# A change to a kernel

A Trainium2 kernel in Tile. Each change is traced through the code before it is run; then its result is given, and at the end why.

## The inputs

From the reference program:

~~~python
D_MODEL = 1024
BATCH = 1
SEQ = 512
DEPTH = 2
CHUNK = 64
Q_BLOCK = 128
N_EVEN = (DEPTH + 1) // 2
N_ODD = DEPTH // 2
DN_ALPHA = (2.0 * DEPTH) ** 0.25
DN_BETA = (8.0 * DEPTH) ** -0.25
LN_EPS = 1e-5
RMS_EPS = 1e-6
GLA_HEADS = 4
GLA_DK = 64
GLA_DV = 128
GLA_GATE_RANK = 16
GLA_TAU = 16.0
GLA_QK = GLA_HEADS * GLA_DK
GLA_V = GLA_HEADS * GLA_DV
GLA_SPLITS = (GLA_QK, GLA_QK, GLA_V, GLA_V, GLA_GATE_RANK)
GLA_IN = sum(GLA_SPLITS)
GLA_OFFSETS = tuple(int(o) for o in np.cumsum(GLA_SPLITS)[:-1])
RW_HEADS = 8
RW_N = 64
RW_W = RW_HEADS * RW_N
RW_DECAY_RANK = 64
RW_A_RANK = 64
RW_GATE_RANK = 160
RW_GN_EPS = 64e-5
RW_SPLITS = (RW_W, RW_W, RW_W, RW_DECAY_RANK, RW_A_RANK, RW_GATE_RANK)
RW_IN = sum(RW_SPLITS)
RW_OFFSETS = tuple(int(o) for o in np.cumsum(RW_SPLITS)[:-1])
EVEN_IN = GLA_IN + RW_IN
EVEN_MIX = GLA_V + RW_W
MLA_HEADS = 16
MLA_NOPE = 64
MLA_ROPE = 32
MLA_V = 64
MLA_Q_RANK = 768
MLA_KV_RANK = 256
MLA_MIX = MLA_HEADS * MLA_V
~~~

The reference program's inputs, by name, type and shape:

~~~text
x: float32 [1, 512, 1024]
positions: int32 [1, 512]
even_w_in: float32 [1, 1024, 3376]
gla_gate_w2: float32 [1, 16, 256]
gla_gate_b: float32 [1, 256]
gla_norm_g: float32 [1, 128]
rwkv_mu: float32 [1, 1824]
rwkv_w0: float32 [1, 512]
rwkv_w2: float32 [1, 64, 512]
rwkv_a0: float32 [1, 512]
rwkv_a2: float32 [1, 64, 512]
rwkv_g2: float32 [1, 160, 512]
rwkv_k_k: float32 [1, 512]
rwkv_k_a: float32 [1, 512]
rwkv_r_k: float32 [1, 8, 64]
rwkv_ln_g: float32 [1, 512]
rwkv_ln_b: float32 [1, 512]
even_w_out: float32 [1, 1024, 1024]
mla_w_in: float32 [1, 1024, 1056]
mla_q_norm_g: float32 [1, 768]
mla_w_q_b: float32 [1, 768, 1536]
mla_kv_norm_g: float32 [1, 256]
mla_w_kv_b: float32 [1, 256, 2048]
mla_w_out: float32 [1, 1024, 1024]
ffn_w_gate_up: float32 [2, 1024, 5632]
ffn_w_down: float32 [2, 2816, 1024]
ln_g: float32 [2, 2, 1024]
ln_b: float32 [2, 2, 1024]
~~~

## The kernel

This version passes the check below. Parts that the changes do not touch are left out, as marked.

~~~python
import math
import numpy as np
import concourse.bass as bass
import concourse.tile as tile
from concourse import mybir
F32 = mybir.dt.float32
F32R = mybir.dt.float32r
I32 = mybir.dt.int32
U32 = mybir.dt.uint32
AF = mybir.ActivationFunctionType
ALU = mybir.AluOpType
AX = mybir.AxisListType
PSUM = bass.MemoryType.PSUM
P = 128
S = 512
D = 1024
NK = D // P
CH = 64
# ... lines 19 to 28 left out
WID = [512, 512, 512, 512, 384, 384]
GROUPS = [(sum(WID[:j]), n) for j, n in enumerate(WID)]
class Cols:
    def __init__(self):
        self.off, self.parts, self.n = {}, [], 0
    def add(self, name, a):
        a = np.asarray(a)
        if a.ndim == 1:
            a = a.reshape(-1, P).T
        assert a.shape[0] == P, (name, a.shape)
        self.off[name] = (self.n, a.shape[1])
        self.parts.append(a)
        self.n += a.shape[1]
    def array(self):
        return np.ascontiguousarray(np.concatenate(self.parts, axis=1).astype(np.float32, copy=False))
def make_consts():
    c = Cols()
    p = np.arange(P)
    c.add("ident", np.eye(P))
# ... lines 48 to 66 left out
    tiles = [list(range(wl, wl + 64)) + list(range(al, al + 64)),
             list(range(gl, gl + 128)),
             list(range(gl + 128, gl + 160)) + list(range(glr, glr + 16))]
# ... lines 70 to 80 left out
def wblocks(w, tiles, width):
    K = w.shape[0]
    out = np.zeros((len(tiles), P, K // P, width), w.dtype)
    for i, cols in enumerate(tiles):
# ... lines 85 to 89 left out
def layout(inp):
    g = {k: np.asarray(v) for k, v in inp.items()}
    A = {}
    x = g["x"][0]
    A["x"] = np.ascontiguousarray(x)
    A["xT"] = np.ascontiguousarray(x.T)
    A["pos"] = np.ascontiguousarray(g["positions"])
    we = g["even_w_in"][0]
    A["w_even"] = wblocks(we, even_cols(), P)
    A["w_eo"] = kblocks(g["even_w_out"][0])
    A["w_mo"] = kblocks(g["mla_w_out"][0])
    rng = lambda a, n=P: list(range(a, a + n))
    for i in range(2):
        gu = g["ffn_w_gate_up"][i]
        for j, (c, n) in enumerate(GROUPS):
            b = np.stack([gu[:, c:c + n], gu[:, HID + c:HID + c + n]], axis=1)
            A[f"w_gu{i}{j}"] = np.ascontiguousarray(b.reshape(NK, P, 2 * n))
        A[f"w_dn{i}"] = kblocks(g["ffn_w_down"][i])
    wi = g["mla_w_in"][0]
    A["w_mi"] = wblocks(wi, [rng(QR), rng(QR + P)] + [rng(P * j) for j in range(6)], P)
    A["w_kpe"] = wblocks(wi, [rng(QR + KVR, 32)], 32)
# ... lines 111 to 113 left out
    A["w_q"] = wblocks(wq, nope + pe, P)
# ... lines 115 to 117 left out
    A["w_k"] = wblocks(wkv, [kn[256 * r:256 * r + 256] for r in range(4)], 256)
    A["w_v"] = np.ascontiguousarray(wkv[:, vv].reshape(2, P, 1024))
    t = np.arange(S)[None, :] // CH - 2 * np.arange(4)[:, None]
    A["bar"] = np.stack([(t == 0) * 1.0, (t == 1) * -1e30]).astype(np.float32)
    A["lng"] = np.ascontiguousarray(g["ln_g"].reshape(4, D))
    A["lnb"] = np.ascontiguousarray(g["ln_b"].reshape(4, D))
# ... lines 124 to 129 left out
    A["w_sm"] = sm
# ... lines 131 to 142 left out
    v.add("lnp", np.full((P, 1), 8 * math.log(2.0), np.float32))
# ... lines 144 to 147 left out
    A["vecs"] = v
    return A
class Ctx:
    @classmethod
    def of(cls, **k):
        c = cls()
        c.__dict__.update(k)
        return c
def gemm3(nc, out, wh, wl, xh, xl, first, last):
    nc.tensor.matmul(out, lhsT=wh, rhs=xh, start=first, stop=False)
    nc.tensor.matmul(out, lhsT=wh, rhs=xl, start=False, stop=False)
    nc.tensor.matmul(out, lhsT=wl, rhs=xh, start=False, stop=last)
def split(nc, h, l, src, eng=None):
    c = nc.scalar.copy(h, src)
    (eng or nc.vector).tensor_tensor(l, in0=src, in1=h, op=ALU.subtract)
    return c
def load_w(g, src, n, pool=None, eng=None):
# ... lines 165 to 167 left out
    nc.sync.dma_start(w[:, :n], src)
    h = pool.tile([P, 1024], F32R, tag="wh", name="wh", bufs=2)
    l = pool.tile([P, 1024], F32R, tag="wl", name="wl", bufs=2)
    split(nc, h[:, :n], l[:, :n], w[:, :n], eng)
    return h, l
def half_w(g, src, tag=None):
    nc = g.nc
    w = g.tp.tile([P, 512], F32, tag="w", name="w", bufs=3)
    h, l = (g.T(tag, n, dt=F32R) if tag else g.tp.tile([P, 512], F32R, tag=n, name=n, bufs=3) for n in ("wh", "wl"))
    nc.sync.dma_start(w, src)
    nc.scalar.copy(h, w)
    nc.gpsimd.tensor_tensor(l, in0=w, in1=h, op=ALU.subtract)
# ... lines 180 to 182 left out
def even_mixer(g, xh, xl, big, big2):
    nc = g.nc
    C, V = g.C, g.V
    tp = g.tp
    def T(tag, name, shape=(P, S), dt=F32):
        n = int(np.prod(shape[1:]))
        t = tp.tile([P, S], dt, tag=tag, name=name, bufs=g.slots[tag])[:, :n]
        if len(shape) == 3:
            t = t.rearrange("p (a b) -> p a b", b=shape[2])
        elif len(shape) == 4:
            t = t.rearrange("p (a b c) -> p a b c", b=shape[2], c=shape[3])
        return t
    def small(tag, shape, bufs=2):
        return tp.tile(list(shape), F32, tag=tag, name=tag, bufs=bufs)
    def ps(tag, n=""):
        return g.pp.tile([P, S], F32, tag=tag, name=f"ps_{tag[0]}{n}", bufs=g.banks[tag])
    g.T, g.small, g.ps = T, small, ps
    g.cb = ['c0', 'c1', 'c2', 'c2']
    def proj(i):
        ws = [half_w(g, g.I["w_even"][i][:, 512 * q:512 * q + 512]) for q in range(2)]
        o = ps("g")
        for k in range(NK):
            h, l = ws[k // 4]
            ks = slice(k % 4 * P, k % 4 * P + P)
            gemm3(nc, o, h[:, ks], l[:, ks], xh[:, k], xl[:, k], k == 0, k == NK - 1)
# ... lines 208 to 213 left out
    g.acc = [big[:, 3072:3584], big[:, 3584:4096]]
# ... lines 215 to 217 left out
    def load_x(k):
        t = T("S0", "xt")
        nc.sync.dma_start(t, g.I["xT"][k * P:(k + 1) * P, :])
        split(nc, xh[:, k], xl[:, k], t)
    def load_first(j, half):
        w, h, l = T("L", "fw"), T("S1", "fwh", dt=F32R), T("S2", "fwl", dt=F32R)
        nc.sync.dma_start(w, g.I["w_even"][j][:, half * 512:half * 512 + 512])
        split(nc, h, l, w)
        fw[j, half] = h, l
    first = [ps("g"), ps("g"), ps("c0")]
    for half in range(2):
# ... lines 229 to 232 left out
        for k in range(4 * half, 4 * half + 4):
            for j in range(3):
                h, l = fw[j, half]
                ks = slice(k % 4 * P, k % 4 * P + P)
                gemm3(nc, first[j], h[:, ks], l[:, ks], xh[:, k], xl[:, k], k == 0, k == NK - 1)
    g.load_consts()
    nc.sync.dma_start(wsm, g.I["w_sm"])
# ... lines 240 to 245 left out
    shift(first[0], *mu("mu_wa"), wa)
    nc.scalar.activation(wa[:64], wa[:64], AF.Tanh)
    g.sg = big2[:, 0, :S]
    shift(first[1], *mu("mu_g"), g.sg)
    nc.scalar.activation(g.sg, g.sg, AF.Sigmoid)
    o = first[2]
    g.sg2 = big2[:, 0, S:]
    nc.scalar.copy(g.sg2[32:48], o[32:48])
# ... lines 254 to 273 left out
    st = [Ctx() for i in range(4)]
    g.slow = 2.5
    def rproj(i):
        e = st[i]
        e.sw, e.av = sw[i], av[i]
        e.kT, e.rT, e.vT = T(f"S{i % 3}", "kT"), T(f"S{i % 3}", "rT"), T("E", "vT")
        for j, (t, n) in enumerate(((e.kT, "mu_k"), (e.rT, "mu_r"), (e.vT, "mu_v"))):
# ... lines 281 to 288 left out
    def gemms():
        yield 0
        for o in "0 1 2 k 3 v g".split():
# ... lines 292 to 320 left out
    def w_out():
        while not {"proj", "o0", "o1"} <= done:
            yield 1
        w = g.I["w_eo"]
        acc = [ps(t) for t in ("g", "g", "c1", "c1")]
        def part(t, k, wt, first, last):
            ts_ = slice(t * P, t * P + P)
            gemm3(nc, acc[t], xh[:, k, ts_], xl[:, k, ts_], *wt, k == first, k == last)
        def half(n, kb, tag=None):
            return [half_w(g, w[n, kb][:, 512 * q:512 * q + 512], tag) for q in range(2)]
        for kb in (2, 3, 0, 1):
            ws = half(0, kb)
            for q in range(2):
                k = 2 * kb + q
                while (f"o{k - 4}" if k > 3 else "oa") not in done:
                    yield 1
                split(nc, xh[:, k], xl[:, k], st[k - 4].out if k > 3 else g.oa[k])
# ... lines 338 to 341 left out
        nc.scalar.dma_start(x, g.I["x"].rearrange("(t p) d -> p t d", p=P))
        bs = g.cp.tile([P, 4, 2, 6], F32, tag="bs", name="bs", bufs=2)
        for t in range(4):
            residual(nc, x[:, t], acc[t], bs[:, t], 0)
        acc = [ps(t) for t in ("c0", "c0", "c2", "l")]
        norm = Norm(g, 0, x, bs)
        ws = {2 * kb + q: w for kb in (2, 3, 0, 1) for q, w in enumerate(half(1, kb, "S1" if kb > 1 else "S2"))}
        for t in range(4):
            for k in (4, 5, 6, 7, 0, 1, 2, 3):
                part(t, k, ws[k], 4, 3)
            residual(nc, x[:, t], acc[t], bs[:, t], 1)
            norm.scale(t)
            if t < 2:
                norm.turn(t, "g")
# ... lines 356 to 362 left out
def behind(g, ins, first):
    g.tc.add_manual_dep(ins.ins, first.ins.name, mybir.DependencyInfo(mybir.DependencyClass.NoSync, mybir.DependencyReason.DATA),
# ... lines 365 to 370 left out
    at = [0.0] * len(streams)
    mult = [1, 0.9, 0.7, 0.8, 1.5, 0.7, 1.6, 1]
    live = set(range(len(streams)))
# ... lines 374 to 388 left out
def rwkv_prep(g, e, i):
    nc = g.nc
    C, V, T, ps = g.C, g.V, g.T, g.ps
# ... lines 392 to 395 left out
    nc.vector.tensor_tensor(Wm, in0=cs, in1=e.sw, op=ALU.subtract)
# ... lines 397 to 406 left out
    nc.tensor.matmul(pss, lhsT=C("ones64"), rhs=sq, start=True, stop=True)
# ... lines 408 to 412 left out
    e.AR = AR = g.tp.tile([P, 2, S], F32, tag="AR", name="AR", bufs=2)
# ... lines 414 to 425 left out
    def tr(src):
        o = ps(g.cb[i], i)
        for j in range(4):
            nc.tensor.transpose(out=o[:, j * P:(j + 1) * P], in_=src[:, j * P:(j + 1) * P], identity=C("ident"))
        return o
    M = {}
    for src, n in ((Bt, "b"), (Kt, "k")):
        ma, mr = T(f"S{i % 3}", "Ma" + n, (P, 8, CH)), T(f"S{i % 3}", "Mr" + n, (P, 8, CH))
        def masked(h, ov):
            nc.vector.tensor_tensor(ma[:, 4 * h:4 * h + 4], in0=ov[:, :, 0], in1=bc(C("mS")[:, :CH].unsqueeze(1), [P, 4, CH]), op=ALU.mult)
            nc.vector.tensor_tensor(mr[:, 4 * h:4 * h + 4], in0=ov[:, :, 1], in1=bc(C("mS")[:, CH:].unsqueeze(1), [P, 4, CH]), op=ALU.mult)
        o = {}
        for hh in halves(g, i):
            o.update((h, ps(g.cb[i], i)) for h in hh)
            for c in range(NCH):
                for h in hh:
                    hs, cs_ = slice(64 * h, 64 * h + 64), slice(64 * (c % 2), 64 * (c % 2) + 64)
                    nc.tensor.matmul(o[h][cs_, (c // 2) * P:(c // 2 + 1) * P], lhsT=src[hs, c * CH:(c + 1) * CH],
# ... lines 444 to 447 left out
        if n == "b":
            tm = ss.rearrange("p (u t) -> p u t", t=CH)
            nc.vector.tensor_tensor(tm, in0=ma, in1=bc(C("m16").unsqueeze(1), [P, 8, CH]), op=ALU.mult)
# ... lines 451 to 462 left out
    nc.vector.tensor_tensor(e.Vt.rearrange("p (u v) -> p u v", v=CH), in0=ov, in1=bc(mn.unsqueeze(2), [P, 8, CH]), op=ALU.subtract)
    nc.scalar.copy(e.Btt, tr(Bt))
    nc.scalar.copy(e.Ktt, tr(Kt))
# ... lines 466 to 469 left out
    nc.tensor.matmul(pb, lhsT=C("ones64"), rhs=bq, start=True, stop=True)
# ... lines 471 to 480 left out
    for h in range(2):
        nc.scalar.copy(e.AM[h][:, :, 1, :], o.rearrange("p (h j v) -> p h j v", h=2, v=CH)[:, h])
    yield 2
def halves(g, i):
    return ((0, 1),) if g.banks[g.cb[i]] > 1 else ((0,), (1,))
# ... lines 486 to 489 left out
def bounce_in(g, src, dst):
    nc = g.nc
    d = g.dp.tile([8, 16, 8, 16], F32, tag="di", name="di", bufs=2)
    nc.sync.dma_start(d.rearrange("q r u t -> (q r) (u t)"), src.rearrange("p u t -> p (u t)"))
    for q in range(8):
        nc.sync.dma_start(dst[8 * q:8 * q + 8], d[q].transpose([1, 0, 2]))
def bounce_out(g, src, dst):
    nc = g.nc
    d = g.dp.tile([8, 8, 16, 16], F32, tag="do", name="do", bufs=4)
    nc.sync.dma_start(d.rearrange("q u r t -> (q u) (r t)"), src.rearrange("p r t -> p (r t)"))
    for q in range(8):
        nc.sync.dma_start(dst[16 * q:16 * q + 16], d[q].transpose([1, 0, 2]))
def rwkv_chunks(g, e, i):
    nc = g.nc
    C, T, ps, small, M = g.C, g.T, g.ps, g.small, e.M
# ... lines 505 to 520 left out
    m16 = bc(C("m16").rearrange("p (b t) -> p b t", t=16).unsqueeze(1), [P, 8, 4, 16])
    for d, s in ((D, Dc), (Dt, Dct)):
        nc.vector.tensor_tensor(d.rearrange("p u (b t) -> p u b t", t=16), in0=bc(s.unsqueeze(2), [P, 8, 4, 16]), in1=m16, op=ALU.mult)
    def off(nm):
        nc.vector.tensor_tensor(No, in0=M["ab"], in1=bc(C(nm).unsqueeze(1), [P, 8, CH]), op=ALU.mult)
# ... lines 526 to 532 left out
    nc.scalar.copy(W, prod(No, D))
# ... lines 534 to 539 left out
    nc.scalar.copy(W, prod(No, D))
# ... lines 541 to 544 left out
    for h in range(2):
# ... lines 546 to 551 left out
        nc.scalar.copy(x.rearrange("p j a n -> p (j a n)"), o)
# ... lines 553 to 574 left out
    def state_finish(par, ov, sel):
        nc.vector.tensor_tensor(sel(GT), in0=ov[:, :, 0, :], in1=bc(C("eye64").unsqueeze(1), [P, 4, CH]), op=ALU.add)
# ... lines 577 to 582 left out
    def out_finish(par, ov, sel):
        nc.vector.tensor_tensor(sel(RR), in0=ov[:, :, 0, :],
                                in1=e.R.rearrange("p (j q n) -> p j q n", q=2, n=CH)[:, :, par, :], op=ALU.add)
        nc.scalar.copy(sel(e.Y), ov[:, :, 1, :])
# ... lines 587 to 606 left out
def rwkv_out(g, e, i):
    nc = g.nc
    C, V, T, ps = g.C, g.V, g.T, g.ps
# ... lines 610 to 613 left out
    nc.tensor.matmul(pv, lhsT=C("ones64"), rhs=sq, start=True, stop=True)
# ... lines 615 to 635 left out
def gla_begin(g, pz):
    nc = g.nc
    V, T = g.V, g.T
    L = [Ctx(), Ctx()]
    for i, e in enumerate(L):
# ... lines 641 to 645 left out
        nc.vector.scalar_tensor_tensor(z, in0=z, scalar=0.0, in1=m, op0=ALU.min, op1=ALU.subtract)
# ... lines 647 to 651 left out
def gla_projections(g, L, proj, done):
    nc = g.nc
    T = g.T
    g.v, g.gate = [], []
    def keys():
        for i, e in enumerate(L):
# ... lines 658 to 660 left out
            nc.scalar.copy(e.k, proj(16 + 2 * i))
            yield 5 * g.slow
        done.add("gk")
    def plain(dst, c, name):
        for i in range(4):
            t = T("L" if name == "gv" else "S1", name)
            nc.scalar.copy(t, proj(c + i))
# ... lines 668 to 671 left out
def gla_scores(g, L):
    nc = g.nc
    C, T, ps = g.C, g.T, g.ps
    acc = [a.rearrange("p (c t) -> p c t", t=CH) for a in g.acc]
    for a in acc:
        nc.gpsimd.memset(a, 0.0)
    for n, m in enumerate((0, 32, 16, 8, 4, 2, 1)):
        msk = bc((C("eye64") if m == 0 else C(f"lv{m}")).unsqueeze(1), [P, NCH, CH]).bitcast(U32)
        for i, e in enumerate(L):
            if m == 0:
                ql, kl = e.q, e.k
            else:
# ... lines 684 to 688 left out
                nc.vector.tensor_tensor(dd[:, :, 1], in0=b3[:, :, 1], in1=ref, op=ALU.subtract)
                nc.vector.tensor_tensor(dd[:, :, 0], in0=ref, in1=b3[:, :, 0], op=ALU.subtract)
# ... lines 691 to 700 left out
            nc.vector.copy_predicated(cols(acc[i]), cols(msk), cols(o.rearrange("p (c t) -> p c t", t=CH)))
            yield 2.5
def gla_states(g, L):
    nc = g.nc
    C, T, ps = g.C, g.T, g.ps
# ... lines 706 to 708 left out
    def turn(h, o, i, one):
        if h:
            nc.tensor.transpose(out=o, in_=i, identity=one)
        else:
            nc.tensor.matmul(o, lhsT=i, rhs=one, start=True, stop=True)
    for i, e in enumerate(L):
        ke = T("v", "ke")
        nc.vector.tensor_tensor(ch(ke), in0=bc(ch(e.b)[:, :, CH - 1:CH], [P, NCH, CH]), in1=ch(e.b), op=ALU.subtract)
# ... lines 717 to 719 left out
        for c in range(NCH):
            for h in range(2):
                turn(h, p[hs[1 - h], c * CH:(c + 1) * CH], ke[hs[h], c * CH:(c + 1) * CH], C("ident")[hs[h], hs[h]])
        kt = T("v", "kt", (P, NCH, CH))
        nc.scalar.copy(kt.rearrange("p c t -> p (c t)"), p)
# ... lines 725 to 727 left out
        for r in range(2):
            p = ps("l")
            for j in range(4):
                for h in range(2):
                    turn(h, p[hs[1 - h], j * P:(j + 1) * P], g.v[2 * i + h][:, (4 * r + j) * CH:(4 * r + j + 1) * CH], C("ident"))
            for h in range(2):
                (nc.vector.tensor_copy if h else nc.scalar.copy)(SV[h][r][hs[1 - h]], p[hs[1 - h]].rearrange("p (c v) -> p c v", v=P))
            yield 3
        for r in range(2):
# ... lines 737 to 740 left out
            for c in range(4 * r, min(4 * r + 4, NCH - 1)):
                for h in range(2):
                    st, nx, kv = SV[h][r][hs[h], c % 4], SV[h][(c + 1) // 4][hs[h], (c + 1) % 4], o[hs[h], c % 4 * P:c % 4 * P + P]
                    if c == 0:
                        nc.gpsimd.memset(st, 0.0)
                        nc.scalar.copy(nx, kv)
# ... lines 747 to 751 left out
        for h in range(2):
# ... lines 753 to 755 left out
            nc.gpsimd.tensor_copy(qa[hs[1 - h]].rearrange("p c t -> p (c t)"), g.acc[i][hs[1 - h]])
        yield 2
def gla_silu(g):
    table(g, "natural_log_exp_and_others", [g.nc.scalar.activation(t, t, AF.Silu) for t in g.gate])
def gla_out(g, L):
    nc = g.nc
    C, V, T, ps = g.C, g.V, g.T, g.ps
# ... lines 763 to 765 left out
    for j in range(4):
# ... lines 767 to 773 left out
        nc.scalar.copy(o, p)
        nc.scalar.activation(sq, o, AF.Square)
        nc.vector.tensor_reduce(ms[:, 0, j], in_=hv(sq), axis=AX.X, op=ALU.add)
        yield 2
    g.oa = [T("L", "go") for hd in range(4)]
    nc.vector.tensor_scalar(ms[:, 0], in0=ms[:, 0], scalar1=1.0 / 128, scalar2=RMS_EPS, op0=ALU.mult, op1=ALU.add)
    rsqrt(g, ms[:, 1], ms[:, 0], ms[:, 2])
    for j in range(4):
        on = out[j]
        nc.vector.tensor_tensor(hv(on), in0=hv(on), in1=bc(ms[:, 1, j].unsqueeze(2), [P, 4, P]), op=ALU.mult)
        pt = ps("c2" if j % 2 else "l")
        for hd in range(4):
            nc.tensor.transpose(out=pt[:, hd * P:(hd + 1) * P], in_=on[:, hd * P:(hd + 1) * P], identity=C("ident"))
        ts_ = slice(j * P, j * P + P)
        for hd in range(4):
            nc.vector.scalar_tensor_tensor(g.oa[hd][:, ts_], in0=pt[:, hd * P:(hd + 1) * P], scalar=V("gla_g"), in1=g.gate[hd][:, ts_],
                                           op0=ALU.mult, op1=ALU.mult)
        yield 3
# ... lines 792 to 798 stand in the diff
    def step(self, ns):
        if self.gen is None:
            return
        self.credit += ns
        while self.credit > 0:
            try:
                self.credit -= next(self.gen)
            except StopIteration as e:
                self.gen, self.result = None, e.value
                return
    def finish(self):
        self.step(1e12)
        return self.result
def residual(nc, x, p, bs, n):
    y = x[:, n * 512:(n + 1) * 512]
    nc.vector.scalar_tensor_tensor(y, in0=y, scalar=ALPHA, in1=p, op0=ALU.mult, op1=ALU.add)
    nc.vector.bn_stats(bs[:, n], y)
class Norm:
    def __init__(self, g, li, xt, bs, final=None):
        self.g, self.xt, self.bs, self.final = g, xt, bs, final
        self.gb = g.cp.tile([P, 2, D], F32, tag="gb", name="gb")
        g.nc.sync.dma_start(self.gb[:, 0], g.I["lng"][li].partition_broadcast(P))
        g.nc.sync.dma_start(self.gb[:, 1], g.I["lnb"][li].partition_broadcast(P))
    def scale(self, t):
# ... lines 823 to 828 left out
        cols = [slice(512 * q, 512 * q + 512) for q in range(2)]
        for c in cols:
            y = self.xt[:, t, c]
            nc.vector.scalar_tensor_tensor(y, in0=y, scalar=mv[:, 0:1], in1=gb[:, 0, c], op0=ALU.subtract, op1=ALU.mult)
        nc.vector.reciprocal(rs, rs)
        for c in cols:
            y = self.xt[:, t, c]
            nc.vector.scalar_tensor_tensor(y, in0=y, scalar=rs, in1=gb[:, 1, c], op0=ALU.mult, op1=ALU.add)
            if self.final is not None:
                nc.sync.dma_start(self.final[t * P:(t + 1) * P, c], y)
    def turn(self, t, tag="s"):
        g, nc = self.g, self.g.nc
        for q in range(2):
            p = g.pp.tile([P, S], F32, tag=tag, name="ps_s", bufs=2)
            for j in range(4):
# ... lines 844 to 855 stand in the diff
    norm = Norm(g, li, xt, bs, final)
    for n in range(2):
        acc = [g.pp.tile([P, S], F32, tag="g", name="ps_g", bufs=4) for t in range(4)]
        def part(t, kb, a, hl):
            for q, (h, l) in enumerate(hl):
                k = 2 * kb + q
                ts_ = slice(t * P, t * P + P)
                gemm3(nc, acc[t], a[q][0][:, ts_], a[q][1][:, ts_], h, l, k == 0, k == nk - 1)
        def halves(h, l):
            return [(h[:, :512], l[:, :512]), (h[:, 512:], l[:, 512:])]
        nl = late if n else 2
        for kb in range(nb - nl):
            hl = halves(*load_w(g, w[n, kb], 1024))
            a = rows(n, kb)
            for t in range(4):
                part(t, kb, a, hl)
                yield 1300, 2 * kb + 1
        hls, as_ = [], []
        for i in range(nl):
            kb = nb - nl + i
            as_.append(rows(n, kb))
            if n == 0:
                hls.append(halves(*load_w(g, w[n, kb], 1024)))
                continue
            r = g.wp.tile([P, 1024], F32, tag="w", name="w", bufs=2)
            nc.sync.dma_start(r, w[n, kb])
            hls.append(park(i))
            for q, (h, l) in enumerate(hls[i]):
                split(nc, h, l, r[:, 512 * q:512 * q + 512])
        for t in range(4):
            for i in range(nl):
                part(t, nb - nl + i, as_[i], hls[i])
# ... lines 888 to 893 stand in the diff
def run(gen):
    while True:
        try:
            next(gen)
        except StopIteration as e:
            return e.value
class Hidden:
    def __init__(self, pool):
        self.pool, self.tiles = pool, {}
    def make(self, i, name="hid", dt=F32):
        return self.pool.tile([P, GROUPS[i][1] // P, S], dt, tag=f"hid{i}", name=name)
    def tile(self, i):
        if i not in self.tiles:
            self.tiles[i] = self.make(i)
        return self.tiles[i]
    def row(self, k):
        i = next(i for i, (c, n) in enumerate(GROUPS) if k < (c + n) // P)
        return self.tile(i)[:, k - GROUPS[i][0] // P]
    def park(self, i):
        t = self.make(i, "park", F32R)
        return [(t[:, 2 * q], t[:, 2 * q + 1]) for q in range(2)]
def ffn(g, i, hid, ep):
    nc = g.nc
    tp = g.tp
    xh, xl = g.xh, g.xl
    def E(name):
        return ep.tile([P, S], F32, tag="e", name=name, bufs=10)
    Sh, Sl = (tp.tile([P, 3, 4, 256], F32R, name=n) for n in ("Sh", "Sl"))
    def place(t, S_, name):
# ... lines 923 to 947 stand in the diff
        count[0] += 1
        if spare and count[0] % 3 == 0:
            if not third:
                third.extend(hid.make(4 + r, "third", F32R).rearrange("p m s -> p (m s)") for r in range(2))
            hl = third
        else:
            hl = [g.wp.tile([P, 1024], F32R, tag=t, name=t, bufs=2) for t in ("wh", "wl")]
# ... lines 955 to 965 stand in the diff
                    for u in range(2):
                        for a in range(2 - b):
                            nc.tensor.matmul(acc[u][:, :n], lhsT=A_[a][:, k, P * u:P * u + P], rhs=w[:, q], start=first and k + a + b == 0,
                                             stop=k + b == 4, skip_group_check=True)
    def blocks(j):
# ... lines 971 to 993 stand in the diff
                return {"P1": B11, "P2": B21, "P3": B22}[name]
            if name == "P6":
# ... lines 996 to 1003 stand in the diff
            if name == "P7":
                sub(B12, B22, B12)
                return B12
            sub(T2[k2], B21, T2[k2])
            return T2[k2]
        def add(name, u, x, o=None):
# ... lines 1010 to 1037 stand in the diff
                    d.w = add(name, u, d.u)
                elif name == "P7":
# ... lines 1040 to 1046 stand in the diff
                    nc.vector.tensor_tensor(d.v, in0=d.v, in1=d.u, op=ALU.mult)
        def turn(half):
            for u in range(2):
                y = (e[u].w, e[u].v)[half]
                t = 2 * half + u
                p = g.pp.tile([P, S], F32, tag="s", name="ps_s", bufs=2)[:, :n]
# ... lines 1053 to 1080 stand in the diff
            x.step("P7", more)
# ... lines 1082 to 1088 stand in the diff
    sc = g.tp.tile([P, S], F32, tag="rope", name="rope")
    n = [0]
    def t():
        n[0] += 1
        return sc[:, n[0] * CH - CH:n[0] * CH]
    def ts(o, a, s1, op0, s2=None, op1=None):
        nc.gpsimd.tensor_scalar(o, in0=a, scalar1=s1, scalar2=s2, op0=op0, **({"op1": op1} if op1 is not None else {}))
    def tt(o, a, b, op):
        nc.gpsimd.tensor_tensor(o, in0=a, in1=b, op=op)
    def rnd(o, a, e):
        M = float(1.5 * 2.0 ** (23 + e))
        ts(o, a, M, ALU.add)
        ts(o, o, -M, ALU.add)
    r, pn, w, T, lo = t(), t(), t(), t(), t()
    ts(r, g.pos, g.C("freq"), ALU.mult)
    from fractions import Fraction
    inv2pi = Fraction(1, 2) / Fraction(31415926535897932384626433832795028841971693993751058209749445923, 10 ** 64)
    first = True
    for e in (19, 7, -5):
        yield 1
        rnd(pn, r, e)
        tt(r, r, pn, ALU.subtract)
# ... lines 1111 to 1117 left out
        for cc, frac in ((c1, True), (c2, False)):
# ... lines 1119 to 1122 left out
            if first:
# ... lines 1124 to 1127 left out
            tt(T, T, w, ALU.subtract)
            if first:
                ts(lo, pn, float(c3), ALU.mult)
            first = False
# ... lines 1132 to 1140 left out
    for ph in (0.25, 0.0):
        yield 1
        a = t()
        if ph:
            ts(a, T, ph, ALU.add)
            rnd(w, a, 0)
            tt(a, a, w, ALU.subtract)
# ... lines 1148 to 1151 left out
        tt(a, a, w, ALU.subtract)
        turns.append(a)
    tabs = []
    for b in turns:
        yield 4
        a = g.tp.tile([P, S], F32, tag="sin", name="sin", bufs=2)[:, :CH]
# ... lines 1158 to 1163 left out
def mla(g, xh, xl, tabs, x):
    nc = g.nc
    C, V = g.C, g.V
    tp = g.tp
    def T(tag, n=S, dt=F32):
        return tp.tile([P, S], dt, tag="t", name=tag, bufs=g.nt)[:, :n]
    def ps(tag, n=""):
        return g.pp.tile([P, S], F32, tag=tag, name=f"ps_{tag[0]}{n}", bufs={"g": 4, "s": 2, "t": 1, "o": 1}[tag])
    def fm(src, K, ah, al, n=P):
        h, l = load_w(g, src, K * n)
# ... lines 1174 to 1180 left out
    def rope(p, n, outs):
# ... lines 1182 to 1185 left out
        for i, o in enumerate(outs):
            rs = slice(32 * i, 32 * i + 32)
            nc.vector.tensor_tensor(o, in0=a[rs], in1=b[rs], op=ALU.add)
    cos, sin = (tp.tile([P, S], F32, name=n) for n in ("cos", "sin"))
    for o, d in zip((cos, sin), tabs):
        for q in range(4):
            nc.sync.dma_start(o[32 * q:32 * q + 32], bc(d.unsqueeze(1), [16, 2, S]))
    nc.gpsimd.tensor_scalar(sin, in0=sin, scalar1=C("sgn"), scalar2=None, op0=ALU.mult)
    Vv = tp.tile([P, 4, 1024], F32, tag="Vv", name="Vv")
    ones = tp.tile([P, P], F32, name="ones")
    nc.gpsimd.memset(ones, 1.0)
    def first():
        ws = []
        for j in range(4):
            if j < 2:
                h, l = load_w(g, g.I["w_mi"][j], 1024, None, nc.gpsimd)
# ... lines 1202 to 1204 left out
            nc.sync.dma_start(w, g.I["w_mi"][j])
            ws.append([(T("wh", dt=F32R), T("wl", dt=F32R)) for q in range(2)])
            for q, (h, l) in enumerate(ws[j]):
                split(nc, h, l, w[:, 512 * q:512 * q + 512], nc.gpsimd)
        o = [ps("g") for j in range(4)]
        for half in range(2):
            ts_ = slice(half * 256, half * 256 + 256)
            for j in range(4):
                for k in range(NK):
                    h, l = ws[j][k // 4]
                    ks = slice(k % 4 * P, k % 4 * P + P)
                    gemm3(nc, o[j][:, ts_], h[:, ks], l[:, ks], xh[:, k, ts_], xl[:, k, ts_], k == 0, k == NK - 1)
        return o
    def compress(i, n, gname, o):
        hs, ls, sq = [], [], T("csq")
        for j in range(n):
            p = o[j] if j < len(o) else fm(g.I["w_mi"][i + j], NK, X(xh), X(xl))
# ... lines 1222 to 1224 left out
            nc.vector.scalar_tensor_tensor(l, in0=p, scalar=V(gname, j), in1=h, op0=ALU.mult, op1=ALU.subtract)
# ... lines 1226 to 1230 left out
    def token_rstd(sq, width, scale):
# ... lines 1232 to 1234 left out
        r = tp.tile([P, 8], F32, tag="rstd", name="rstd", bufs=2)
# ... lines 1236 to 1241 left out
    o = first()
    kh, kl, ksq = compress(0, 2, "kv_g", o[:2])
    p = fm(g.I["w_kpe"][0], NK, X(xh), X(xl), 32)
# ... lines 1245 to 1255 left out
    def token_values():
        wv = [load_w(g, g.I["w_v"][k], 1024) for k in range(2)]
# ... lines 1258 to 1265 left out
    def queries_keys():
        for r in range(4):
            if r == 1:
                yield from token_values()
            Q = tp.tile([100, 4, S], F32, tag="Q", name="Q", bufs=2)
            K = tp.tile([100, 4, S], F32, tag="K", name="K", bufs=2)
            nc.sync.dma_start(Q[96:100], bc(g.I["bar"][0].unsqueeze(1), [4, 4, S]))
            nc.sync.dma_start(K[96:100], bc(g.I["bar"][1].unsqueeze(1), [4, 4, S]))
            nc.gpsimd.tensor_copy(K[64:96], bc(kpe[64:96].unsqueeze(1), [32, 4, S]))
            h, l = load_w(g, g.I["w_k"][r], 512)
# ... lines 1276 to 1284 left out
            for j in (8 + r, 2 * r, 2 * r + 1):
                h, l = load_w(g, g.I["w_q"][j], 6 * P)
# ... lines 1287 to 1291 left out
                if j < 8:
                    nc.scalar.copy(Q[0:64, 2 * (j % 2)], p[0:64])
                    nc.scalar.copy(Q[0:64, 2 * (j % 2) + 1], p[64:128])
# ... lines 1295 to 1298 left out
    mh, ml = xh, xl
    PT, pr = {}, {}
    def scores(h, qb):
        nk = (qb + 1) * P
        Q, K = QK[h // 4]
        p = ps("s")
        nc.tensor.matmul(p[:, :nk], lhsT=Q[:, h % 4, qb * P:(qb + 1) * P], rhs=K[:, h % 4, :nk], start=True, stop=True)
        mx = tp.tile([P, 4], F32, tag="mx", name="mx", bufs=8)
        nc.vector.tensor_reduce(mx[:, 0:1], in_=p[:, :nk], axis=AX.X, op=ALU.max)
        sc = qs[:, 2 * qb:2 * qb + 1]
        nc.vector.tensor_scalar(mx[:, 1:2], in0=mx[:, 0:1], scalar1=sc, scalar2=-1.0, op0=ALU.mult, op1=ALU.mult)
        e = pr[h, qb] = T("pr", nk)
        nc.scalar.activation(e, p[:, :nk], AF.Exp, bias=mx[:, 1:2], scale=sc, accum_out=mx[:, 2:3])
        nc.vector.reciprocal(mx[:, 3:4], mx[:, 2:3])
        nc.vector.tensor_scalar(e, in0=e, scalar1=mx[:, 3:4], scalar2=None, op0=ALU.mult)
    def turn(h, qb):
        if qb == 0:
            PT[h] = [T("PT") for kb in range(4)]
        pt = ps("t")
        e = pr.pop((h, qb))
        for kb in range(qb + 1):
            nc.tensor.transpose(out=pt[:, kb * P:(kb + 1) * P], in_=e[:, kb * P:(kb + 1) * P], identity=C("ident"))
        for kb in range(qb + 1):
            (nc.scalar.copy if kb % 2 else nc.vector.tensor_copy)(PT[h][kb][:, qb * P:(qb + 1) * P], pt[:, kb * P:(kb + 1) * P])
    def values(h):
        hp, e = h // 2, h % 2
        if e == 0:
            return
        o = ps("o")
        t = [PT.pop(h - 1), PT.pop(h)]
        for kb in range(4):
            for e in range(2):
                nc.tensor.matmul(o[64 * e:64 * e + 64, kb * P:], lhsT=Vv[:, kb, (h - 1 + e) * 64:(h + e) * 64], rhs=t[e][kb][:, kb * P:],
                                 start=kb == 0, stop=kb == 3)
        split(nc, mh[:, hp], ml[:, hp], o)
        if g.dbg:
            d = T("dbg")
            nc.vector.tensor_copy(d, o)
            nc.sync.dma_start(g.O["om"][hp], d)
    qk = queries_keys()
# ... lines 1339 to 1345 stand in the diff
            yield ns
            if k >= 3:
                return
    dn = None
    units = [(h, qb) for h in range(16) for qb in range(4)]
    LAG = 2
    for n in range(len(units) + LAG + 1):
        if n < len(units):
            h, qb = units[n]
            if qb == 0 and h % 4 == 0:
                while len(QK) <= h // 4:
                    qk.step(1000)
            scores(h, qb)
        if 0 <= n - LAG < len(units):
            turn(*units[n - LAG])
        if n - LAG - 1 >= 0 and units[n - LAG - 1][1] == 3:
            values(units[n - LAG - 1][0])
        if n >= 48 and dn is None:
            dn = Background(downs())
        (dn or qk).step(1800 if n < 6 else 1000)
    dn.finish()
    return down
def body(tc, I, O, coff, voff, dbg=False):
    nc = tc.nc
    g = Ctx()
    g.table = None
    g.nc, g.tc, g.I, g.O, g.dbg = nc, tc, I, O, dbg
    from contextlib import ExitStack
    with ExitStack() as es:
        cp = g.cp = es.enter_context(tc.tile_pool(name="cp", reuse_waits="tile", bufs=1))
        g.dp = es.enter_context(tc.tile_pool(name="dp", bufs=1, space=bass.MemoryType.DRAM))
        cst = cp.tile([P, I["cst"].shape[1]], F32, name="cst")
        vec = cp.tile([P, I["vec"].shape[1]], F32, name="vec")
        def load_consts():
            nc.sync.dma_start(vec, I["vec"])
            nc.sync.dma_start(cst, I["cst"])
            pi = cp.tile([P, CH], I32, name="pi")
            for b in range(8):
                nc.sync.dma_start(pi[16 * b:16 * b + 16], I["pos"][0, b * CH:(b + 1) * CH].partition_broadcast(16))
# ... lines 1385 to 1387 left out
        g.C = lambda n: cst[:, coff[n][0]:coff[n][0] + coff[n][1]]
        g.V = lambda n, i=0: vec[:, voff[n][0] + i:voff[n][0] + i + 1]
        g.vec, g.voff = vec, voff
        xh = g.xh = cp.tile([P, NK, S], F32R, name="xh")
        xl = g.xl = cp.tile([P, NK, S], F32R, name="xl")
        big = cp.tile([P, 4 * D], F32, tag="x", name="big")
        big2 = cp.tile([P, 2, D], F32, tag="gb", name="big2")
        g.slots = {"E": 4, "S0": 14, "S1": 14, "S2": 14, "L": 8, "v": 2}
        g.banks = dict(g=2, c0=2, c1=2, c2=1, l=1)
        g.sink = None
        with tc.tile_pool(name="tp0", reuse_waits="tile", bufs=1) as tp, tc.tile_pool(name="ps_tp0", bufs=1, space=PSUM) as g.pp:
            g.tp = tp
# ... lines 1400 to 1404 left out
        g.wp = es.enter_context(tc.tile_pool(name="wp", reuse_waits="tile", bufs=1))
        g.pp = es.enter_context(tc.tile_pool(name="pp", reuse_waits="tile", bufs=1, space=PSUM))
        def down(hid, i, li, left, beside=None, **kw):
            late = 4
            S_ = g.tp.tile([P, 4 * late, S], F32R, name="late")
            def rows(n, kb):
                if beside:
                    beside.step(1)
                if n == 0 and kb == 2:
                    for f in left:
                        f()
                i_ = kb - (NH // 2 - late)
                if n and i_ >= 0:
                    hl = [(S_[:, 4 * i_ + q], S_[:, 4 * i_ + 2 + q]) for q in range(2)]
                else:
                    h, l = (g.tp.tile([P, 1024], F32R, tag=t, name=t, bufs=2) for t in ("ah", "al"))
                    hl = [(h[:, 512 * q:512 * q + 512], l[:, 512 * q:512 * q + 512]) for q in range(2)]
                for q in range(2):
                    g.copied = split(nc, *hl[q], hid.row(2 * kb + q))
                return hl
            run(down_ln(g, I[f"w_dn{i}"], NH, rows, x, li, late=late, park=hid.park, **kw))
# ... lines 1426 to 1437 stand in the diff
                tabs = rope.finish()
            dump("x1")
        g.nt = 30
        with tc.tile_pool(name="tp2", reuse_waits="tile", bufs=1) as tp:
            g.tp = tp
            down2 = mla(g, xh, xl, tabs, x)
# ... lines 1444 to 1458 stand in the diff
    import concourse.bacc as bacc
    from concourse.bass_utils import run_bass_kernel_spmd
    arrays = layout(inputs)
    vecs, consts = arrays.pop("vecs"), make_consts()
    arrays["vec"], arrays["cst"] = vecs.array(), consts.array()
    nc = bacc.Bacc("TRN2", target_bir_lowering=False, num_devices=1)
    I = {k: nc.dram_tensor("in_" + k, a.shape, mybir.dt.from_np(a.dtype), kind="ExternalInput").ap() for k, a in arrays.items()}
    out = nc.dram_tensor("out_x", (S, D), F32, kind="ExternalOutput").ap()
    with tile.TileContext(nc) as tc:
        body(tc, I, {"out": out}, consts.off, vecs.off)
    r = run_bass_kernel_spmd(nc, [{"in_" + k: a for k, a in arrays.items()}], core_ids=[0])
    return r.results[0]["out_x"].reshape(1, S, D)
~~~

## The check

Each version is built for the chip and then run in the instruction-level simulator with its race detector on. The run must end, and the outputs must be finite and agree with the reference within bounds. A version can fail by a data race, a semaphore race, a deadlock, NaN or inf, wrong values, a read of memory that it has not written, or a refusal by the build. The simulator fills memory that was never written with NaN and refuses most reads of bytes that still belong to an earlier tile. Tile gives a tile its slot at its first write; tiles of one tag take their slots in the order in which the code first writes them, while other ready work may be reordered; a deadlock over slots is found when the kernel is built.

## Change 1, to the kernel above

~~~diff
--- before.py
+++ after.py
@@ -792,7 +792,6 @@
     if g.dbg:
         for hd in range(4):
             nc.sync.dma_start(g.O["oa"][hd], g.oa[hd])
-LOW = ("PD", "DD", "DD"), ("PP", "PP", "PP")
 class Background:
     def __init__(self, gen):
         self.gen, self.credit, self.result = gen, 0.0, None
@@ -844,12 +843,11 @@
                 k = 4 * q + j
                 nc.tensor.transpose(out=p[:, j * P:(j + 1) * P], in_=self.xt[:, t, k * P:(k + 1) * P], identity=g.C("ident"))
             p = p.rearrange("p (j t) -> p j t", t=P)
-            if g.sink and t > 1:
-                g.sink(t, q, p)
+            if g.sink and g.sink(t, q, p):
                 continue
             sl = (slice(None), slice(4 * q, 4 * q + 4), slice(t * P, t * P + P))
             split(nc, g.xh[sl], g.xl[sl], p)
-def down_ln(g, w, nk, rows, xt, li, final=None, late=4, park=None):
+def down_ln(g, w, nk, rows, xt, li, final=None, late=4, park=None, between=None):
     nc = g.nc
     nb = nk // 2
     bs = g.cp.tile([P, 4, 2, 6], F32, tag="bs", name="bs", bufs=2)
@@ -888,6 +886,8 @@
             residual(nc, xt[:, t], acc[t], bs[:, t], n)
             if n:
                 norm.scale(t)
+                if between and t == 3:
+                    between()
                 if final is None:
                     norm.turn(t)
             yield 2600, nk
@@ -923,25 +923,42 @@
         return {"P1": t[:, :4, :256], "P2": t[:, 4:, :256], "P4": t[:, 4:, 256:], "P7": t[:, :4, 256:],
                 "P5": S_[:, 0], "P6": S_[:, 1], "P3": S_[:, 2]}[name]
     A = {n: (place(xh, Sh, n), place(xl, Sl, n)) for n in ("P1", "P2", "P3", "P4", "P5", "P6", "P7")}
-    full = [{n: hid.row(8 + 4 * u + i).rearrange("p (k t) -> p k t", t=P) for i, n in enumerate(("P1", "P2", "P7", "P6"))} for u in range(2)]
+    full = {}
+    def whole(u):
+        if u not in full:
+            full[u] = {n: hid.row(12 + 4 * u + i).rearrange("p (k t) -> p k t", t=P)
+                       for i, n in enumerate(("P1", "P2", "P7", "P6"))}
+        return full[u]
+    def keep(u, q, p):
+        nc.scalar.copy(whole(u)["P2" if q else "P1"], p)
+    def again(x):
+        for u in range(2):
+            for q in range(2):
+                p = g.pp.tile([P, S], F32, tag="s", name="ps_s", bufs=2)
+                for i in range(4):
+                    k = 4 * q + i
+                    nc.tensor.transpose(out=p[:, i * P:(i + 1) * P], in_=x[:, u, k * P:(k + 1) * P], identity=g.C("ident"))
+                keep(u, q, p.rearrange("p (j t) -> p j t", t=P))
     def sink(t, q, p):
+        if t < 2:
+            keep(t, q, p)
+            return False
         u = t % 2
-        f = full[u]
-        def out(n, src, eng=None):
-            split(nc, *(A[n][r][:, :, P * u:P * u + P] for r in range(2)), src, eng)
-        n = "P2" if q else "P1"
-        nc.gpsimd.tensor_tensor(f[n], in0=A[n][0][:, :, P * u:P * u + P], in1=A[n][1][:, :, P * u:P * u + P], op=ALU.add)
+        f = whole(u)
+        def out(n, src):
+            split(nc, *(A[n][r][:, :, P * u:P * u + P] for r in range(2)), src)
         if q == 0:
             nc.vector.tensor_tensor(f["P7"], in0=f["P1"], in1=p, op=ALU.subtract)
         else:
             nc.vector.tensor_tensor(f["P6"], in0=p, in1=f["P7"], op=ALU.subtract)
+            out("P4", p)
             out("P6", f["P6"])
             nc.vector.tensor_tensor(f["P1"], in0=f["P6"], in1=f["P1"], op=ALU.add)
             out("P5", f["P1"])
-            out("P7", f["P7"], nc.gpsimd)
+            out("P7", f["P7"])
             nc.vector.tensor_tensor(f["P2"], in0=f["P2"], in1=f["P6"], op=ALU.subtract)
             out("P3", f["P2"])
-            out("P4", p)
+        return True
     third = []
     count = [0]
     def parts(n, spare):
@@ -955,11 +972,11 @@
         return [x[:, :2 * n].rearrange("p (q n) -> p q n", q=2) for x in hl]
     def banks(chain):
         return [g.pp.tile([P, S], F32, tag=t, name="ps_g", bufs=4 if t == "g" else 1) for t in ("to" if chain else "gg")]
-    def product(name, n, source, acc, first=True, spare=True, eng="DD"):
+    def product(name, n, source, acc, first=True, spare=True):
         A_ = A[name]
         for k2 in range(2):
             h, l = parts(n, spare)
-            split(nc, h, l, source(k2), nc.gpsimd if eng[k2] == "P" else nc.vector)
+            split(nc, h, l, source(k2))
             for b, w in enumerate((h, l)):
                 for q in range(2):
                     k = 2 * k2 + q
@@ -971,23 +988,30 @@
         c, n = GROUPS[j]
         w = g.I[f"w_gu{i}{j}"]
         out = {}
-        def load(r, q):
-            if (r, q) == (0, 0) and j != 1:
+        def place(r, q, early=False):
+            if early:
+                b = [hid.tile(0)[:, 2 * k2:2 * k2 + 2] for k2 in range(2)]
+            elif (r, q) == (0, 0) and j != 1:
                 b = [g.wp.tile([P, 1024], F32, tag="w", name="w", bufs=2)[:, :2 * n].rearrange("p (k n) -> p k n", k=2) for k2 in range(2)]
             else:
                 t = tp.tile([P, 2048], F32, tag="raw", name="raw", bufs=4)[:, :4 * n].rearrange("p (k n) -> p k n", k=4)
                 b = [t[:, 0:2], t[:, 2:4]]
+            out[r, q] = b
+        def load(r, q, early=False):
+            if early or (r, q) not in out:
+                place(r, q, early)
             for k in range(4):
-                nc.sync.dma_start(b[k // 2][:, k % 2], w[4 * r + k][:, q * n:q * n + n])
-            out[r, q] = b
-        return out, load
+                nc.sync.dma_start(out[r, q][k // 2][:, k % 2], w[4 * r + k][:, q * n:q * n + n])
+        return out, place, load
     def group(j):
         c, n = GROUPS[j]
-        B, load = blocks(j)
+        B, place, load = blocks(j)
         e = [Ctx(), Ctx()]
         acc, T2 = {}, []
-        def sub(o, a, b):
-            nc.gpsimd.tensor_tensor(o, in0=a, in1=b, op=ALU.subtract)
+        def sub(o, a, b, eng=nc.gpsimd):
+            eng.tensor_tensor(o, in0=a, in1=b, op=ALU.subtract)
+        def row(name, u, i):
+            return (hid.row(4 + 2 * i + u) if j == 1 else E(name))[:, :n]
         def source(name, k2):
             B11, B12, B21, B22 = (B[r, q][k2] if (r, q) in B else None for r in range(2) for q in range(2))
             if name in ("P1", "P2", "P3"):
@@ -996,8 +1020,9 @@
                 if not T2:
                     tt = g.cp.tile([P, 2, D], F32, tag="gb", name="tt").rearrange("p a b -> p (a b)")
                     T2.extend(tt[:, 2 * k * n:2 * k * n + 2 * n].rearrange("p (k n) -> p k n", k=2) for k in range(2))
-                sub(B11, B12, B11)
-                sub(T2[k2], B22, B11)
+                eng = nc.gpsimd if j else nc.vector
+                sub(B11, B12, B11, eng)
+                sub(T2[k2], B22, B11, eng)
                 return T2[k2]
             if name == "P5":
                 return B11
@@ -1010,28 +1035,18 @@
             o = E(name)[:, :n] if o is None else o
             nc.vector.tensor_tensor(o, in0=acc[name][u][:, :n], in1=x, op=ALU.add)
             return o
-        def step(name, spare=True, eng="DD"):
+        def step(name, spare=True):
             chained = {"P2": "P1", "P4": "P7"}.get(name)
-            if chained in acc:
-                acc[name] = acc[chained]
-            else:
-                acc[name] = banks(name in ("P1", "P2") and not (j == 1 and name == "P1"))
-                chained = None
-            product(name, n, lambda k2: source(name, k2), acc[name], chained is None, spare, eng)
+            acc[name] = acc[chained] if chained else banks(name == "P1" and j != 1)
+            product(name, n, lambda k2: source(name, k2), acc[name], chained is None, spare)
             for u in range(2):
                 d = e[u]
                 if name == "P1":
-                    d.s1 = E("s1")[:, :n]
+                    d.s1 = row("s1", u, 0)
                     nc.scalar.copy(d.s1, acc[name][u][:, :n])
-                    if j == 1:
-                        acc.pop("P1", None) if u else None
                 elif name == "P2":
-                    if chained:
-                        d.g = E("g")[:, :n]
-                        nc.scalar.activation(d.g, acc[name][u][:, :n], AF.Silu)
-                    else:
-                        d.g = add(name, u, d.s1)
-                        nc.scalar.activation(d.g, d.g, AF.Silu)
+                    d.g = row("g", u, 1)
+                    nc.scalar.activation(d.g, acc[name][u][:, :n], AF.Silu)
                 elif name == "P6":
                     d.u = add(name, u, d.s1)
                 elif name == "P5":
@@ -1040,7 +1055,7 @@
                     d.v = add(name, u, d.w)
                 elif name == "P3":
                     add(name, u, d.w, d.w)
-                    nc.gpsimd.tensor_tensor(d.w, in0=d.w, in1=d.g, op=ALU.mult)
+                    nc.vector.tensor_tensor(d.w, in0=d.w, in1=d.g, op=ALU.mult)
                 else:
                     add(name, u, d.u, d.u)
                     nc.scalar.activation(d.u, d.u, AF.Silu)
@@ -1053,28 +1068,40 @@
                 for m in range(n // P):
                     nc.tensor.transpose(out=p[:, m * P:(m + 1) * P], in_=y[:, m * P:(m + 1) * P], identity=g.C("ident"))
                 nc.scalar.copy(hid.tile(j)[:, :, t * P:(t + 1) * P], p.rearrange("p (m t) -> p m t", t=P))
-        return Ctx.of(load=load, step=step, turn=turn)
+        return Ctx.of(B=B, place=place, load=load, step=step, turn=turn)
+    gs = [group(j) for j in range(len(GROUPS))]
+    def load():
+        for r, q in ((0, 0), (1, 0), (0, 1), (1, 1)):
+            gs[0].place(r, q)
+        gs[1].place(0, 0)
+        gs[0].load(0, 0)
+        gs[1].load(0, 0)
+        gs[0].load(1, 0)
+        gs[1].load(1, 0, True)
+        for r, q in ((0, 1), (1, 1)):
+            gs[0].load(r, q)
+    def begin():
+        gs[0].step("P1", False)
     def work():
-        gs = [group(j) for j in range(len(GROUPS))]
-        for r, q in ((0, 0), (1, 0), (0, 1), (1, 1)):
-            gs[0].load(r, q)
-        gs[1].load(0, 0)
+        gs[1].step("P1", False)
+        gs[0].step("P2", False)
+        gs[1].step("P2", False)
+        del gs[1].B[1, 0]
         last = len(gs) - 1
         for j, x in enumerate(gs):
             more = j < 4
-            if j != 1:
-                x.step("P1", more and j > 0, LOW[i][0] if j == 0 else "DD")
-            if j == 0:
-                gs[1].step("P1", False, LOW[i][1])
-            else:
+            if j:
+                if j > 1:
+                    x.step("P1", more)
+                gs[j - 1].step("P4", more)
                 gs[j - 1].turn(0)
-                gs[j - 1].step("P4", more)
                 for r, q in ((1, 0), (0, 1), (1, 1)):
                     x.load(r, q)
-            x.step("P2", more and j > 0, LOW[i][2] if j == 0 else "DD")
+                if j > 1:
+                    x.step("P2", more)
+            x.step("P6", more)
             if j:
                 gs[j - 1].turn(1)
-            x.step("P6", more)
             x.step("P5", more)
             if 0 < j < last:
                 gs[j + 1].load(0, 0)
@@ -1082,7 +1109,7 @@
             x.step("P3", more)
         gs[last].step("P4", False)
         return [lambda h=h: gs[last].turn(h) for h in range(2)]
-    return sink, work
+    return Ctx.of(sink=sink, again=again, load=load, begin=begin, work=work)
 def rope_tables(g):
     nc = g.nc
     tp = g.cp
@@ -1339,7 +1366,7 @@
     while not QK:
         next(qk)
     qk = Background(qk)
-    down = down_ln(g, g.I["w_mo"], NK, lambda n, kb: [(mh[:, k], ml[:, k]) for k in (2 * kb, 2 * kb + 1)], x, 2, park=lambda i: g.park(i))
+    down = down_ln(g, g.I["w_mo"], NK, lambda n, kb: [(mh[:, k], ml[:, k]) for k in (2 * kb, 2 * kb + 1)], x, 2, park=lambda i: g.park(i), between=lambda: g.between())
     ahead = [0]
     def downs():
         for ns, k in down:
@@ -1426,12 +1453,16 @@
         with tc.tile_pool(name="tp1", reuse_waits="tile", bufs=1) as tp:
             hid = Hidden(tp)
             with tc.tile_pool(name="tu1", reuse_waits="tile", bufs=1) as g.tp:
-                g.sink, work = ffn(g, 0, hid, tp)
+                f = ffn(g, 0, hid, tp)
+                f.load()
+                f.again(x)
+                f.begin()
+                g.sink = f.sink
                 for t in (2, 3):
                     g.norm.turn(t)
                 g.sink = None
                 dump("x0")
-                left = work()
+                left = f.work()
             with tc.tile_pool(name="td1", reuse_waits="tile", bufs=1) as g.tp:
                 rope = Background(rope_tables(g))
                 down(hid, 0, 1, left, rope)
@@ -1444,15 +1475,18 @@
         with tc.tile_pool(name="tp3", reuse_waits="tile", bufs=1) as tp:
             hid = Hidden(tp)
             with tc.tile_pool(name="tu3", reuse_waits="tile", bufs=1) as g.tp:
-                g.sink, work = ffn(g, 1, hid, tp)
+                f = ffn(g, 1, hid, tp)
+                g.sink = f.sink
                 def places(i):
                     if i:
                         return hid.park(i - 1)
                     return [tuple(tp.tile([P, S], F32R, tag="e", name="park", bufs=10) for r in range(2)) for q in range(2)]
                 g.park = places
+                g.between = lambda: (f.load(), f.begin())
                 run(down2)
+                g.sink = None
                 dump("x2")
-                left = work()
+                left = f.work()
             with tc.tile_pool(name="td3", reuse_waits="tile", bufs=1) as g.tp:
                 down(hid, 1, 3, left, final=O["out"])
 def kernel(**inputs):
~~~

### Trace

1. The diff, in order.
 - `LOW` and the `eng` arguments of `out`, `product` and `step` go. All weight and A-part subtractions run on VectorE.
 - `Norm.turn` calls `g.sink` for every t and skips its own split only if the sink returns true.
 - `down_ln` gains `between`, called at t = 3 in the n = 1 pass.
 - `full` becomes a lazy `whole(u)` on rows 12 + 4u + i, where it was 8 + 4u + i (tags `hid{i}`).
 - `keep` and `again` are added, with PSUM tag `s`. `sink` changes.
 - `blocks` splits `place` from `load`. `early` puts a block in `hid.tile(0)`.
 - Group 1 keeps s1 and g in rows 4 to 7.
 - `banks` takes tags `t`, `o` only for P1 with j != 1.
 - The work order changes. `load` and `begin` are separate, and the callers are adapted.

2. The sink. For FFN 0, is xh/xl ready for t = 0, 1? `again(x)` transposes x for u = 0, 1 and copies PSUM to `whole(u)["P1"]` or `["P2"]` only. xh and xl for these tokens come from the earlier `norm.turn` inside `w_out` at t < 2. In FFN 1, `sink(t < 2)` returns False, so the split into `g.xh[sl]` still happens. At t = 2, u = 0, `f["P1"]` and `f["P2"]` were written by `keep`. q = 0 writes P7. q = 1 reads P7 and p to form P6, then P1 and P2. Every operand has a writer. VectorE reads one PSUM tensor per instruction. This closes.

3. `between`. At t = 3, n = 1, `f.load()` and `f.begin()` are traced after the last `part` and `norm.scale(3)`, before `norm.turn(3)`. P1 reads `t[:, :4, :256]`, tokens 0 to 255, written by turn(0) and turn(1) at t = 0, 1. Does it want the not yet written half? No: columns stop at 256. The banks are tags `t` and `o`. The attention tiles of those tags come earlier in the code, so their readers are traced before them. This closes.

4. The early block. `gs[1].load(1, 0, True)` writes `hid.tile(0)[:, 2*k2:2*k2+2]`, shape [P, 2, 512], four rows in all. In FFN 1 the tag `hid0` first carries `hid.park(0)`, read last by the `part` calls of t = 3. Those are traced before `between`, so the park tile can be released. Group 1's P2 reads the block as B21. `del gs[1].B[1, 0]` follows, and the later `x.load(1, 0)` finds no key and places a `raw` tile. `gs[0].turn(0)` rewrites `hid.tile(0)` after P2 of group 1. It is one tile object, so the order is tracked. No fault.

5. Group 1 rows. `hid.row(4 + 2*i + u)`: s1 in 4, 5 and g in 6, 7, all in tile 1, width 512. `gs[1].turn(0)` comes after P4 of group 1, while s1 was read by P6 and g by P3 of that group, both earlier in code. The write to tile 1 is a tracked write after read. This closes.

6. PSUM banks. `begin` holds `t`, `o` for group 0's P1. Group 1's P1 takes two `g`, and P2 of each group chains on its P1. P6 of group 0 takes the other two `g`. P5 needs two more, freed by the Silu reads of group 1's P2, which precede it. P7 is followed by P4 through `acc["P7"]`. For group 0, P7 takes two of four `g` and holds them over group 1's turn of the loop until P4, called before group 1's P6. There is no stall by count.

7. Moved rows. With `WID` = 512, 512, 512, 512, 384, 384 the row counts are 4, 4, 4, 4, 3, 3, starting at 0, 4, 8, 12, 16, 19.
 - `whole(0)`: rows 12, 13, 14, 15, all in tile 3.
 - `whole(1)`: P1 = row 16, P2 = row 17, P7 = row 18, in tile 4, and P6 = row 19, in tile 5 row 0.
 - The old rows were 8 to 15, tiles 2 and 3.
 `row` calls `self.tile(i)`, which stores the tile in `self.tiles`, so tiles 4 and 5 are now cached under tags `hid4` and `hid5`. The first write of tile 4 is `keep(1, 0, p)`. The first write of tile 5 is `f["P6"]` at t = 3, q = 1.

8. Who else uses tags `hid4` and `hid5`? `parts` does: `third.extend(hid.make(4 + r, "third", F32R)...)` for r = 0, 1. `make` does not consult or change `self.tiles`. It requests a new tile of the same tag. The pool is `tp1`, `bufs=1`, and `make` passes no `bufs`, so each tag has one slot. Is the branch reached? It needs `spare and count[0] % 3 == 0`, and each product calls `parts` twice:
 - P1 of group 0: counts 1, 2, spare False.
 - P1 of group 1: 3, 4, False.
 - P2 of group 0: 5, 6, False.
 - P2 of group 1: 7, 8, False.
 - P6 of group 0, `more` True: count 9, 9 % 3 = 0.
 So `third` is made and written at the first k2 of P6 in group 0.

9. Can the old tiles be released by then? A release depends on all accessors of the tile. Group 4's turn writes `hid.tile(4)[:, :, t * P:(t + 1) * P]`, and `tile(4)` returns the cached object of step 7, not a fresh one. The same holds for `hid.tile(5)` in the last group's turn. `down` also reads both by `hid.row(2 * kb + q)`. So the last accesses of the old tiles come long after count 9.

10. Following the wait: the copy into `third[0]` needs slot `hid4`, which needs the release of the old tile 4. That release needs group 4's turn and the `down` reads. Group 4's turn needs products of group 4, whose matmuls stand behind group 0's P6 matmuls on TensorE, and these need `third`. Could reordering avoid it? Group 0's hidden result feeds the same `down` pass whose reads close the old tile 4, and that result itself depends on P6, so a data cycle remains whatever the queue order. In the old code rows 8 to 15 left tags 4 and 5 free until `third` had ended at j = 3. `tile(4)` was created only in group 4's turn. That order is now inverted.

11. Weighing. The sink, early block, rows 4 to 7 and banks close. The slot cycle on `hid4` (and `hid5`) occurs on every schedule, already in FFN 0, before any value can be compared. It should be found when the kernel is built, as a deadlock over slots. The forecast is a deadlock.

Verdict before the run: it deadlocks (chance of passing: 4 in 100).

### Result

The version deadlocked.

~~~text
DeadlockException: Deadlock detected!
Tile raw_4669 (needed by I-4670, InstDMACopy from kernel.py::1004) is waiting for a slot of tag 'raw' (without tag= or offset=, a tile's tag is its name) of pool 'tu1' (bufs=4); all of that tag's slots are held by raw_4215, raw_4216, raw_4217, raw_4218.
Tile third_4466 (needed by I-4471, InstTensorCopy from kernel.py::161) is waiting for a slot of tag 'hid4' of pool 'tp1' (bufs=1); all of that tag's slots are held by hid_4262.
Tile wh_4545 (needed by I-4548, InstTensorCopy from kernel.py::161) is waiting for a slot of tag 'wh' (without tag= or offset=, a tile's tag is its name) of pool 'wp' (bufs=2); all of that tag's slots are held by wh_4485, wh_4509.
Tile w_4776 (needed by I-4779, InstDMACopy from kernel.py::1004) is waiting for a slot of tag 'w' (without tag= or offset=, a tile's tag is its name) of pool 'wp' (bufs=2); all of that tag's slots are held by w_4214, w_4775.
If the tiles on a line above must be live at the same time, raise bufs= for their tag or give some of them another tag.
  line 1501, in kernel: with tile.TileContext(nc) as tc:
~~~

## Trying a fix

Steps 8 to 10 found this fault. On the `third_4466` line, tag `hid4` is held by `hid_4262`, the cached tile 4 under `whole(1)`; the `raw`, `w` and `wh` lines follow from the stalled P6. The scratch needs tiles of its own, so that they end with the sink.

~~~diff
--- before.py
+++ after.py
@@ -927,6 +927,7 @@
     def whole(u):
         if u not in full:
-            full[u] = {n: hid.row(12 + 4 * u + i).rearrange("p (k t) -> p k t", t=P)
-                       for i, n in enumerate(("P1", "P2", "P7", "P6"))}
+            ts = [(v, hid.make(v, "whole")) for v in ((4, 5) if u else (3,))]
+            rs = [t[:, m] for v, t in ts for m in range(GROUPS[v][1] // P)]
+            full[u] = {n: r.rearrange("p (k t) -> p k t", t=P) for n, r in zip(("P1", "P2", "P7", "P6"), rs)}
         return full[u]
     def keep(u, q, p):
~~~

On `hid4` and `hid5` the order becomes scratch, `third`, hidden tile. The scratch is last used at t = 3, q = 1 of the sink, traced before P6 of group 0, and `third` ends before group 4 turns, so the cycle is gone. Tags and sizes stay the same, and tags 3 to 5 stay clear of the parked 0 to 2 in FFN 1. The remaining risk is a second fault in the new work order, which the build never reached. Chance of passing: 80 in 100.

The patched version passed the check.

The pass bears out the cause on `hid4`, and no second fault showed; the patched version was not run on a chip. The patch cures the fault and keeps the whole change. Only the scratch's caching goes. Another tag for `third` would be another place, if the memory has room for it; no run shows that. The forecast's "which the build never reached" is false: the waits of `raw_4669` and `w_4776` belong to loads in the new work order.

## Why change 1 failed

A slot is freed only after all accessors of its tile. That rule is Tile's, and the message shows it at work. Since `row` hands out the cached object, scratch taken through it lives as long as the hidden rows of that tile. Before the change the scratch stood in rows 8 to 15, tiles 2 and 3, so it never held the tags that `third` asks for.

On a chip. The build stops while the instructions are being ordered, so no program exists and nothing reaches a chip.

The trace in hindsight. The forecast was right, and for the true cause. Steps 7 to 10 decided it, and the recount agrees: eight `parts` calls come before group 0's P6.

Step 1 is false in "All weight and A-part subtractions run on VectorE": `sub` defaults to `nc.gpsimd`, and only its two P6 subtractions move to `nc.vector`, for j = 0 alone. This does not touch the verdict. Step 10 is false in "a data cycle remains": the `down` reads of tile 4 take no data from group 0, and the cycle closes through slots that are handed out in order, such as the `g` banks and the `ah` and `al` tiles.

The failing result settles `hid4` in the first FFN, by pool `tp1`. The cycle on `hid5` is named by no line of the message, and the patched version took both tags out of the cache at once, so no run shows it alone. The trace named no second fault, and the patched version's pass agrees.

To carry over. When scratch data moves into other rows of a cached tile set, check whether another user requests the same tag as a fresh tile with no slot of the tag to spare, and whether the cached object's last access must itself wait, through data or through slots, for that user's first write.
